# A change to a kernel

A Trainium2 kernel in raw Bass. Each change is traced through the code before it is run; then its result is given, and at the end why.

## The inputs

From the reference program:

~~~python
D_MODEL = 1024
BATCH = 1
SEQ = 1024
DEPTH = 1
GLA_HEADS = 4
GLA_DK = 64
GLA_DV = 128
GLA_GATE_RANK = 16
GLA_GATE_TAU = 16.0
GLA_CHUNK = 64
DIFF_HEADS = 4
DIFF_DH = 64
DIFF_DV = 2 * DIFF_DH
ROPE_THETA = 500000.0
ROPE_DIM = DIFF_DH // 4
Q_BLOCK = 128
NEG_INF = -1e30
GLA_QK_W = GLA_HEADS * GLA_DK
GLA_V_W = GLA_HEADS * GLA_DV
DIFF_QK_W = DIFF_HEADS * 2 * DIFF_DH
DIFF_V_W = DIFF_HEADS * DIFF_DV
IN_SIZES = (GLA_QK_W, GLA_QK_W, GLA_V_W, GLA_V_W, GLA_GATE_RANK,
            DIFF_QK_W, DIFF_QK_W, DIFF_V_W, D_MODEL, D_MODEL)
D_IN = sum(IN_SIZES)
N_GROUPS = 4
EXPERTS_PER_GROUP = 8
N_EXPERTS = N_GROUPS * EXPERTS_PER_GROUP
TOP_K = 2
D_EXPERT = 512
MOE_BLOCK = 128
NORM_EPS = 1e-6
N_MOD = 6
kernel_name = "hybrid_gla_diffattn_hmoe_block"
~~~

The reference program's inputs, by name, type and shape:

~~~text
x: float32 [1, 1024, 1024]
c: float32 [1, 1024]
positions: int32 [1, 1024]
ada_w: float32 [1, 1024, 6144]
ada_b: float32 [1, 6144]
norm1_g: float32 [1, 1024]
norm2_g: float32 [1, 1024]
w_in: float32 [1, 1024, 5136]
gla_alpha_up: float32 [1, 16, 256]
gla_alpha_b: float32 [1, 256]
gla_out_g: float32 [1, 128]
diff_q_g: float32 [1, 64]
diff_k_g: float32 [1, 64]
diff_lq1: float32 [1, 64]
diff_lk1: float32 [1, 64]
diff_lq2: float32 [1, 64]
diff_lk2: float32 [1, 64]
diff_out_g: float32 [1, 128]
w_branch_a: float32 [1, 512, 1024]
w_branch_b: float32 [1, 512, 1024]
w_out: float32 [1, 1024, 1024]
router_group_w: float32 [1, 1024, 4]
router_group_b: float32 [1, 4]
router_expert_w: float32 [1, 1024, 32]
router_expert_b: float32 [1, 32]
expert_w1: float32 [1, 32, 1024, 512]
expert_w3: float32 [1, 32, 1024, 512]
expert_w2: float32 [1, 32, 512, 1024]
~~~

## The kernel

This version passes the check below. Parts that the changes do not touch are left out, as marked.

~~~python
from contextlib import ExitStack
import numpy as np
import concourse.bass as bass
from concourse import mybir
ALU = mybir.AluOpType
ACT = mybir.ActivationFunctionType
AX = mybir.AxisListType
F32 = mybir.dt.float32
BF16 = mybir.dt.bfloat16
I32 = mybir.dt.int32
U32 = mybir.dt.uint32
ds = bass.ds
P = 128
T = 1024
D = 1024
NT = T // P
KT = D // P
NH = 4
DK = 64
DV = 128
HW = NH * DV
RANK = 16
# ... lines 23 to 28 left out
LAMBDA_INIT = 0.8 - 0.6 * float(np.exp(-0.3 * 0))
# ... lines 30 to 74 left out
TWO_PI_HI = 6.28125
TWO_PI_LO = float(2 * np.pi - 6.28125)
# ... lines 77 to 83 stand in the diff
qk_sq qk_sum qk_sd qk_rs qk_scaled rope_in rope_prod rope_done
mods_ps mods_col gates_done qk_tr qT_done kT_done
head_staged scores_ready max_ready nmax_ready exp_done att_r att_nr att_a att_tr aT_done att_o att_o_done
# ... lines 87 to 93 left out
pad_st tab_done
ew_ld0 ew_ld1 ew_ld2 ew_ld3 ew_ld4 ew_ld5 ew_ld6 ew_ld7 ew_ld8 ew_ld9 tis_ready xg_ld0 xg_ld1 m_tr m_evd m_eva m1_mm m_silu m_hh m2_tr m_hhT m2_mm m_wt m_y sc_done
# ... lines 96 to 102 stand in the diff
            return ctx.enter_context(nc.sbuf_tensor(name, shape, dt))
        s = {n: ctx.enter_context(nc.semaphore(n)) for n in SEMS}
        ada_ld = [s["ada_ld0"], s["ada_ld1"], s["ada_ld2"], s["ada_ld3"]]
        x_ld, xh_ld = [s["x_ld0"], s["x_ld1"]], [s["xh_ld0"], s["xh_ld1"]]
# ... lines 107 to 112 left out
        def bank(b, n=1):
            return PS[:, b:b + n, :].rearrange("p b n -> p (b n)")
        R1 = sb("R1", [P, 12288])
        HT = sb("HT", [P, 8192])
        R2 = sb("R2", [P, 8192])
# ... lines 118 to 120 left out
        ident = sb("ident", [P, P])
# ... lines 122 to 126 left out
        onesf = sb("onesf", [P, P])
# ... lines 128 to 130 left out
        gcols = sb("gcols", [P, 20])
# ... lines 132 to 137 left out
        cact = sb("cact", [P, 4, KT])
        S1 = sb("S1", [P, KT])
        A1 = sb("A1", [P, KT])
# ... lines 141 to 148 left out
        att_rc = sb("att_rc", [P, 2, 3])
        sso = sb("sso", [P, 2, NT * NH])
# ... lines 151 to 157 stand in the diff
        wt = sb("wt", [P, 1])
        ovf = sb("ovf", [P, MAXOV + 1], I32)
# ... lines 160 to 180 left out
        aup = small_w[0:RANK + 1, 0:256]
# ... lines 182 to 205 left out
        tie_i = R2[:, 6624:6656].bitcast(I32)
        onesb = R2[:, 6400:6464].bitcast(BF16)
# ... lines 208 to 214 stand in the diff
        choice_b = R2[:, 7168:7296].bitcast(BF16).rearrange("p (t n) -> p t n", n=NE)
        prior_b = R2[:, 7296:7424].bitcast(BF16).rearrange("p (t n) -> p t n", n=NE)
        total_b = R2[:, 6144:6160].bitcast(BF16)
        U = R1[:, :].rearrange("p (t n) -> p t n", t=NT)
        hT = HT[:, :].rearrange("p (k t) -> p k t", k=KT)
        acc = R2[:, 0:6144].rearrange("p (g n) -> p g n", g=3)
        aw = [R4[:, 2048 * i:2048 * (i + 1)] for i in range(4)]
        wring = R3[:, :].rearrange("p (r k n) -> p r k n", r=2, k=KT)
        x_all = R1[:, 0:8192].rearrange("p (t n) -> p t n", t=NT)
# ... lines 224 to 266 left out
        zrow = R2[:, 7168:8192]
        w_in_v = io["w_in"].rearrange("(k p) n -> p k n", p=P)
        ada_v = io["ada_w"].rearrange("(p j) n -> p j n", j=KT)
        x_v = io["x"].rearrange("(t p) n -> t p n", p=P)
        out_v = out.rearrange("(t p) n -> t p n", p=P)
        xn_v = xn_rows.rearrange("(t p) n -> t p n", p=P)
        w1_v = io["expert_w1"].rearrange("e (p k) n -> e p k n", p=P)
        w3_v = io["expert_w3"].rearrange("e (p k) n -> e p k n", p=P)
        w2_v = io["expert_w2"].rearrange("e (p k) n -> e p k n", p=P)
        def vec(name):
            return io[name].rearrange("(a n) -> a n", a=1)
        def wait_apart(e, *waits):
            values = [v if isinstance(v, int) else e.to_reg(v) for _, v in waits]
            e.wait_ge(s["consts_done"], 1)
            for (sem, _), v in zip(waits, values):
                e.wait_ge(sem, v)
        block = ctx.enter_context(nc.Block())
        @block.sync
        def _(sp_):
            e = sp_
            n_small = {"early_ld": 0, "small_ld": 0}
            def small(dst, src, loaded="small_ld"):
                n_small[loaded] += 1
                e.dma_start(dst, src, allow_slow_non_contiguous=True).then_inc(s[loaded], 16)
            def load_ada(g, j, dynamic):
                if dynamic or g * KT + j >= 4:
# ... lines 293 to 300 stand in the diff
                for c in range(2):
# ... lines 302 to 319 stand in the diff
            for j, nm in enumerate(("diff_lq1", "diff_lk1", "diff_lq2", "diff_lk2")):
                small(lq[:, j, :], io[nm].partition_broadcast(P))
            small(rbias[:, 0:NG], io["router_group_b"].partition_broadcast(P))
            small(rbias[:, NG:NR], io["router_expert_b"].partition_broadcast(P))
            small(wr[:, :, 0:NG], io["router_group_w"].rearrange("(p k) n -> p k n", p=P))
            small(wr[:, :, NG:NR], io["router_expert_w"].rearrange("(p k) n -> p k n", p=P))
            small(A2[:, :], io["norm2_g"].rearrange("(p k) -> p k", p=P))
            small(aup[0:RANK, :], io["gla_alpha_up"])
            small(aup[RANK:RANK + 1, :], vec("gla_alpha_b"))
            small(wlr, w_in_v[:, :, O_GLR:O_GLR + RANK])
            assert n_small == {"early_ld": N_EARLY, "small_ld": N_SMALL}
            e.wait_ge(s["w_ld"], 16)
            e.dma_start(wring[:, 1], w_in_v[:, :, O_DK:O_DK + HW]).then_inc(s["w_ld"], 16)
            with e.Fori(1, 3) as g:
                for j in range(KT):
                    load_ada(g, j, True)
            e.wait_ge(s["consts_done"], 1)
            for u in range(2):
                e.dma_start(out_v[NT + u], zrow).then_inc(s["pad_st"], 16)
                e.dma_start(xn_v[NT + u], zrow).then_inc(s["pad_st"], 16)
# ... lines 340 to 366 left out
            e.dma_start(wout, io["w_out"].rearrange("(k p) n -> p k n", p=P)).then_inc(s["wout_ld"], 16)
# ... lines 368 to 370 left out
            for u in range(2):
                e.dma_start(xh[u], x_v[u]).then_inc(xh_ld[u], 16)
# ... lines 373 to 379 left out
            with e.Fori(0, NT // 2 - 1) as i:
                for u in range(2):
# ... lines 382 to 384 left out
                    e.dma_start(xh[u], x_v[2 * i + u + 2]).then_inc(xh_ld[u], 16)
# ... lines 386 to 407 left out
            with e.If(n_ov > 0):
                with e.Fori(0, n_ov) as j:
# ... lines 410 to 416 left out
                e.wait_ge(xn_st[u], 16 + 16 * NT // 2)
            e.wait_ge(s["pad_st"], 64)
# ... lines 419 to 436 stand in the diff
                            base=0, pattern=[[-1, P]], channel_multiplier=1)
            e.affine_select(out=tri[:, :], in_=tri[:, :], compare_op=ALU.is_ge, fill=0.0,
                            base=0, pattern=[[1, P]], channel_multiplier=-1)
            for n in range(NT):
# ... lines 441 to 455 stand in the diff
            def stage_head(h):
# ... lines 457 to 460 left out
            with e.Fori(1, NH) as h:
# ... lines 462 to 468 left out
            with e.Fori(0, NT // 2) as i:
# ... lines 470 to 477 left out
            with e.Fori(1, NT // 2) as i:
# ... lines 479 to 481 left out
            e.wait_ge(s["mo_mm"], 2 * NT)
# ... lines 483 to 495 stand in the diff
                   channel_multiplier=1)
            e.iota(starts_i[:, 0:NB1], pattern=[[P, NB1]], base=0, channel_multiplier=0)
            e.iota(tok1_i[:, 0:2 * NT].rearrange("p (k t) -> p k t", k=2), pattern=[[0, 2], [P, NT]], base=1,
                   channel_multiplier=1)
# ... lines 500 to 506 stand in the diff
            e.tensor_copy(tok1_col, tok1_i[:, 0:2 * NT]).then_inc(s["mask0"], 1)
            e.memset(R2[:, 0:2048], 0.0).then_inc(s["mask0"], 1)
            for u in range(2):
# ... lines 510 to 516 stand in the diff
                e.indirect_dma_start(xg[u], None, xn_rows,
                                     bass.IndirectOffsetOnAxis(tab_tok[:, TURN[n]:TURN[n] + 1], 0),
# ... lines 519 to 543 left out
            with e.If(n_ov > 0):
                with e.Fori(0, n_ov) as j:
# ... lines 546 to 557 left out
        def _(e):
            def mm(o, l, r, a=True, z=True):
# ... lines 560 to 590 stand in the diff
            for j in range(KT):
                mm(bank(0)[:, j:j + 1], acc[:, 1, 1024 + j:2048:KT], onesf[:, 0:1])
            for j in range(KT):
                mm(bank(0)[:, 8 + j:9 + j], acc[:, 2, j:1024:KT], onesf[:, 0:1])
            for b, (g, o) in enumerate(((1, 0), (1, 512), (2, 1024), (2, 1536))):
                last = mm(bank(4 + b), onesf[:, :], acc[:, g, o:o + 512])
            last.then_inc(s["mods_ps"], 1)
            e.wait_ge(s["gates_done"], 1)
            for t in range(NT):
# ... lines 600 to 603 left out
                for h in range(2 * NH):
                    last = nc.tensor.transpose(bank(4 + 2 * (t % 2) + h // NH)[:, (h % NH) * P:(h % NH + 1) * P],
                                               U[:, t, h * P:(h + 1) * P], ident[:, :])
# ... lines 607 to 623 left out
            def attend(h, between):
# ... lines 625 to 639 left out
                def turn(i):
                    e.wait_ge(s["att_a"], h * NT + i + 3)
# ... lines 642 to 645 left out
                    last.then_inc(s["att_tr"], 1)
                def weigh(i):
                    e.wait_ge(s["aT_done"], h * NT + i + 2)
                    e.wait_ge(s["att_o_done"], h * NT + i + 2)
# ... lines 650 to 652 left out
                    last.then_inc(s["att_o"], 1)
# ... lines 654 to 674 left out
            e.wait_ge(s["att_o_done"], 2 + NH * NT)
# ... lines 676 to 806 left out
            def turn_h2(t, u):
# ... lines 808 to 810 left out
                for k in range(KT):
                    last = nc.tensor.transpose(bank(4 + k // 4)[:, (k % 4) * P:(k % 4 + 1) * P],
                                               xn[u][:, k * P:(k + 1) * P], ident[:, :])
# ... lines 814 to 826 left out
            with e.Fori(0, NT // 2 - 1) as i:
                for u in range(2):
                    step(2 * i + u, u)
            step(NT - 2, 0)
# ... lines 831 to 837 stand in the diff
            mm(bank(5)[0:NE, 288:289], total_b, onesb[:, 0:1]).then_inc(s["rt_sums_mm"], 1)
            def first_slots(x):
# ... lines 840 to 842 left out
            e.wait_ge(s["slots_in"], 1)
            first_slots(0).then_inc(s["rt_sums_mm"], 1)
# ... lines 845 to 851 stand in the diff
            mm(bank(6)[:, 96:128], kmat, onehot_e).then_inc(s["rt_sums_mm"], 1)
            def rows_in(n, u, k):
# ... lines 854 to 856 left out
                for j in range(KT):
                    last = nc.tensor.transpose(bank(j // 4)[:, (j % 4) * P:(j % 4 + 1) * P],
                                               xg[u][:, j * P:(j + 1) * P], ident[:, :])
# ... lines 860 to 891 left out
            def slot_tables():
# ... lines 893 to 895 left out
                mm(bank(5)[:, 448:448 + MAXOV + 1], onesf[0:NE, :], ovf_oh[:, 0:MAXOV + 1]).then_inc(s["rt_sums_mm"], 1)
# ... lines 897 to 940 left out
        def _(e):
            def act(o, i, f, **kw):
                return nc.scalar.activation(o, i, f, **kw)
            for sem, n in ((s["h_eva"], 2), (s["proj_free"], 4), (s["exp_done"], 1), (s["aT_done"], 1), (s["gla_qkT"], 1),
                           (s["gla_o_done"], 1), (s["h2_eva"], 1), (s["m_eva"], 1), (s["m_hhT"], 1), (s["scores_ready"], 1),
                           (s["m2_mm"], 1)):
                e.sem_inc(sem, n)
            e.wait_ge(s["c_ld"], 16)
            act(cact[:, 1, :], cact[:, 0, :], ACT.Exp, scale=-1.0).then_inc(s["cact_1"], 1)
            for g in range(2):
                e.wait_ge(x_ld[g], 16)
                if g == 1:
                    e.wait_ge(s["x_sq"], 1)
                for j in range(4):
                    t = 4 * g + j
                    last = act(WK[:, 1024 * j:1024 * (j + 1)], x_all[:, t, :], ACT.Square, accum_out=xstat[:, 0, t:t + 1])
                last.then_inc(s["x_sq"], 1)
# ... lines 958 to 969 stand in the diff
            e.wait_ge(s["rope_arg"], 1)
            act(sincos[:, 0].rearrange("p t f -> p (t f)"), ang[:, 3, :], ACT.Sin)
            act(sincos[:, 1].rearrange("p t f -> p (t f)"), ang[:, 2, :], ACT.Sin).then_inc(s["rope_sin"], 1)
            def read_section(n, col):
                for t in range(NT):
                    e.wait_ge(s["proj_mm"], n * NT + t + 1)
                    act(U[:, t, ds(col, HW)], bank(t % 4), ACT.Copy).then_inc(s["proj_free"], 1)
            with e.Fori(0, 2) as n:
                read_section(n, n * HW)
            with e.Fori(0, NT // 2) as i:
                for u in range(2):
                    t = 2 * i + u
                    e.wait_ge(s["proj_free"], 4 + NT + t + 1)
                    e.wait_ge(s["qk_sum"], t + 1)
                    act(junk[u], U[:, t, 0:1024], ACT.Square).then_inc(s["qk_sq"], 1)
            e.wait_ge(s["qk_sum"], 2 + NT)
            act(ssqk, ssqk, ACT.Sqrt, scale=1.0 / DK, bias=EPS).then_inc(s["qk_sd"], 1)
            read_section(2, 2 * HW)
            e.wait_ge(s["mods_ps"], 1)
            for b in range(4):
                last = act(gate[:, b // 2, (b % 2) * 512:(b % 2 + 1) * 512], bank(4 + b), ACT.Copy)
            last.then_inc(s["gates_done"], 1)
            for t in range(NT):
                e.wait_ge(s["qk_tr"], t + 1)
                act(qT[:, :, t * P:(t + 1) * P], bank(4 + 2 * (t % 2)).rearrange("p (h t) -> p h t", h=NH),
                    ACT.Copy, scale=gcols[:, 16:17]).then_inc(s["qT_done"], 1)
            e.wait_ge(s["qT_done"], NT)
            act(qs, qT[:, 0, :], ACT.Copy).then_inc(s["head_staged"], 1)
            def attend(h, between):
                def exps(i):
                    e.wait_ge(s["nmax_ready"], h * NT + i + 1)
                    e.wait_ge(s["att_a"], h * NT + i + 1)
                    for c in range(2):
                        last = act(E[:, i % 2, c, 0:(i + 1) * P], bank(2 * c, 2)[:, 0:(i + 1) * P], ACT.Exp,
                                   scale=DK ** -0.5, bias=att_nm[:, i % 2, c:c + 1],
# ... lines 1005 to 1007 left out
                for i in range(NT):
                    if i + 1 < NT:
                        exps(i + 1)
                    e.wait_ge(s["att_tr"], h * NT + i + 3)
                    e.wait_ge(s["att_o"], h * NT + i + 1)
                    act(attnT[i % 2][:, 0:(i + 1) * P], bank(4, 2)[:, 0:(i + 1) * P], ACT.Copy).then_inc(s["aT_done"], 1)
                    between(i)
            def glr_read(i):
                if i % 4 == 3:
                    e.wait_ge(s["glr_mm"], i // 4 + 1)
                    e.wait_ge(s["alr_ones"], 1)
                    act(alrT[0:RANK, (i // 4) * 512:(i // 4 + 1) * 512], bank(7)[0:RANK, :], ACT.Copy).then_inc(s["glr_done"], 1)
            def section_read(n, i, dst):
                e.wait_ge(s["proj_mm"], n * NT + i + 1)
                act(dst, bank(7), ACT.Copy).then_inc(s["proj_free"], 1)
# ... lines 1023 to 1025 left out
            def section_and_square(h, i, dst):
                section_read(h + 2, i, dst)
                e.wait_ge(s["att_o_done"], h * NT + i - NT + 3)
# ... lines 1029 to 1033 left out
            e.wait_ge(s["att_o_done"], 2 + NH * NT)
# ... lines 1035 to 1038 left out
            act(sso[:, 0, :], sso[:, 0, :], ACT.Sqrt, scale=1.0 / DV, bias=EPS).then_inc(s["out_sd"], 1)
# ... lines 1040 to 1042 left out
            act(sp, sp, ACT.Exp, scale=-1.0).then_inc(s["z_step"], 1)
            e.wait_ge(s["z_step"], 3)
            act(sp, sp, ACT.Ln, bias=1.0).then_inc(s["z_step"], 1)
# ... lines 1046 to 1050 left out
            for t in range(NT):
                e.wait_ge(s["ob_tr"], t + 1)
                act(obT[:, :, t * P:(t + 1) * P], bank(4 + t % 2).rearrange("p (h t) -> p h t", h=NH),
                    ACT.Copy, scale=gcols[:, 19:20]).then_inc(s["obT_done"], 1)
# ... lines 1055 to 1058 left out
            act(R2[:, 4096:6144], bank(0, 4), ACT.Exp, scale=-1.0).then_inc(s["eb_done"], 1)
            e.wait_ge(s["dec_mm"], 1)
            act(dec[:, :], bank(7)[:, 0:4 * NT], ACT.Exp).then_inc(s["dec_done"], 1)
            def gla_read(t, u):
                e.wait_ge(s["gla_tr"], t + 1)
                e.wait_ge(s["gla_o"], t + 1)
                act(qkT[u].rearrange("p x t -> p (x t)"), bank(0), ACT.Copy).then_inc(s["gla_qkT"], 1)
# ... lines 1066 to 1092 left out
            act(sso[:, 1, :], sso[:, 1, :], ACT.Sqrt, scale=1.0 / DV, bias=EPS).then_inc(s["out_sd"], 1)
            act(U[:, :, 0:HW], U[:, :, 0:HW], ACT.Silu).then_inc(s["oa_silu"], 1)
            for t in range(NT):
                e.wait_ge(s["oa_tr"], t + 1)
                act(oaT[:, :, t * P:(t + 1) * P], bank(4 * (t % 2)).rearrange("p (h t) -> p h t", h=NH),
                    ACT.Copy, scale=gcols[:, 18:19]).then_inc(s["oaT_done"], 1)
# ... lines 1099 to 1104 left out
            with e.Fori(0, NT // 2) as i:
                for u in range(2):
# ... lines 1107 to 1114 left out
                    act(stat[:, 3, u:u + 1], stat[:, 2, u:u + 1], ACT.Sqrt, scale=1.0 / D, bias=stat[:, 1, u:u + 1]).then_inc(s["x1_sd"], 1)
                    e.wait_ge(s["x1_rs"], 2 * t + 2)
                    act(xn[u][:, 512:D].rearrange("p (k q) -> p q k", k=4), xh[u].rearrange("p (q k) -> p q k", k=KT)[:, :, 4:KT],
                        ACT.Copy, scale=stat[:, 2, u:u + 1]).then_inc(s["xn2_ready"], 1)
                    e.wait_ge(s["h2_tr"], t + 3)
                    for k in range(4):
                        last = act(h2T[u][:, 4 + k, :], bank(5)[:, k * P:(k + 1) * P], ACT.Identity,
                                   scale=A2[:, 4 + k:5 + k], bias=S2[:, 4 + k:5 + k])
# ... lines 1123 to 1127 left out
            def rows_read(n, u):
                e.wait_ge(s["m_tr"], n + 3)
                for k in range(4):
                    last = act(xT[u][:, 4 + k, :], bank(1)[:, k * P:(k + 1) * P], ACT.Identity,
                               scale=A2[:, 4 + k:5 + k], bias=S2[:, 4 + k:5 + k])
# ... lines 1133 to 1137 left out
            def hh_read(n):
                e.wait_ge(s["m2_tr"], n + 2)
                e.wait_ge(s["m2_mm"], n + 1)
                act(hhT.rearrange("p k t -> p (k t)"), bank(4), ACT.Copy).then_inc(s["m_hhT"], 1)
# ... lines 1142 to 1152 left out
            with e.If(n_ov > 0):
                with e.Fori(0, n_ov) as j:
# ... lines 1155 to 1158 left out
        def _(e):
            v = nc.vector
            def tt(o, a, b, op):
                return v.tensor_tensor(o, a, b, op)
            def tsc(o, a, c1, op0, c2=None, op1=None):
                if op1 is None:
                    return v.tensor_scalar(o, a, c1, None, op0)
                return v.tensor_scalar(o, a, c1, c2, op0, op1)
            def stt(o, a, c, b, op0, op1):
# ... lines 1168 to 1221 stand in the diff
                                              scale=1.0, scalar=0.0, op0=ALU.mult, op1=ALU.add,
                                              accum_out=lam[:, j:j + 1])
# ... lines 1224 to 1227 left out
            tsc(lam[:, 4:5], lam[:, 5:6], -LAMBDA_INIT, ALU.add).then_inc(s["lam_done"], 1)
            n_rope = [0]
            def rope(ins):
                n_rope[0] += 1
                ins.then_inc(s["rope_step"], 1)
                e.wait_ge(s["rope_step"], n_rope[0])
            def wrapped(x, tmp):
                for op, lim, turn in ((ALU.is_gt, PI, -2 * np.pi), (ALU.is_lt, -PI, 2 * np.pi)):
                    rope(tsc(tmp, x, lim, op, float(turn), ALU.mult))
                    rope(tt(x, x, tmp, ALU.add))
                rope(tsc(x, x, PI, ALU.min, -PI, ALU.max))
            rope(v.tensor_copy(posf[:, :], pos[:, :]))
            angv = ang[:, 0, :].rearrange("p (t f) -> p t f", f=HALF)
            for f in range(HALF):
                last = tsc(angv[:, :, f], posf[:, :], INV_FREQ[f], ALU.mult)
            rope(last)
            rope(tsc(angi, ang[:, 0, :], float(1 / (2 * np.pi)), ALU.mult))
# ... lines 1245 to 1250 left out
            e.sem_inc(s["rope_arg"], 1)
# ... lines 1252 to 1254 left out
            with e.Fori(0, NT // 2) as i:
                for u in range(2):
                    t = 2 * i + u
                    e.wait_ge(s["qk_sq"], t + 1)
                    v.tensor_reduce(ssqk[:, ds(t * 16, 16)], junk[u].rearrange("p (c d) -> p c d", d=DK),
                                    AX.X, ALU.add).then_inc(s["qk_sum"], 1)
# ... lines 1261 to 1263 left out
            e.wait_ge(s["rope_sin"], 1)
# ... lines 1265 to 1284 left out
            stt(A2[:, :], bank(0)[:, KT:2 * KT], 1.0, A2[:, :], ALU.add, ALU.mult).then_inc(s["mods_col"], 1)
            e.wait_ge(s["pad_st"], 64)
            for t in range(NT):
                e.wait_ge(s["qk_tr"], t + 1)
                tsc(kT[:, :, t * P:(t + 1) * P], bank(5 + 2 * (t % 2)).rearrange("p (h t) -> p h t", h=NH),
                    gcols[:, 17:18], ALU.mult).then_inc(s["kT_done"], 1)
# ... lines 1291 to 1294 left out
            with e.Fori(0, NH) as h:
                def row_max(i):
# ... lines 1297 to 1299 left out
                    tsc(att_nm[:, i % 2, :], att_mx[:, i % 2, :], -DK ** -0.5, ALU.mult).then_inc(s["nmax_ready"], 1)
                def combine(i):
                    n = (i + 1) * P
                    e.wait_ge(s["exp_done"], h * NT + i + 2)
                    e.wait_ge(s["att_o_done"], h * NT + i + 1)
# ... lines 1305 to 1309 left out
                    e.wait_ge(s["att_tr"], h * NT + i + 1)
                    stt(attn[i % 2][:, 0:n], E[:, i % 2, 1, 0:n], att_rc[:, i % 2, 2:3], E[:, i % 2, 0, 0:n],
                        ALU.mult, ALU.add).then_inc(s["att_a"], 1)
                def finish(i):
                    e.wait_ge(s["att_o"], h * NT + i + 3)
                    tsc(qT[:, ds(h, 1), i * P:(i + 1) * P].rearrange("p o d -> p (o d)"), bank(6)[:, 0:DV], att_rc[:, i % 2, 0:1], ALU.mult).then_inc(s["att_o_done"], 1)
# ... lines 1316 to 1332 left out
            stt(sp, bank(0, 4), 0.0, sp, ALU.min, ALU.subtract).then_inc(s["g_done"], 1)
# ... lines 1334 to 1340 left out
            def gla_state(t, u):
                v.tensor_copy(dcur[:, u, :], dec[:, ds(t * 4, 4)]).then_inc(s["gla_dec"], 1)
# ... lines 1343 to 1418 left out
            def residual(t):
# ... lines 1420 to 1431 left out
                tsc(stat[:, 1, u:u + 1], stat[:, 0, u:u + 1], 1.0 / D, ALU.mult, EPS, ALU.add).then_inc(s["x1_rs"], 1)
# ... lines 1433 to 1478 left out
            f = slice(FIXED[0], FIXED[-1] + 1, EPG)
            rt(stt(r1.rearrange("p x t -> p t x"), rank[:, :, f], 1.0, choice_b[:, :, f], ALU.add, ALU.mult))
# ... lines 1481 to 1483 left out
            def first_table(x0, n):
                a = tk[:, 0:n, 0]
                rt(v.tensor_copy(tk[:, 0:n, 0:2], bank(4)[:, 2 * x0:2 * (x0 + n)].rearrange("p (x y) -> p x y", y=2)))
                rt(stt(a, tk[:, 0:n, 1], float(P), a, ALU.mult, ALU.add))
                rt(stt(tk2[:, 0:n], a, 0.0, pad1[:, x0:x0 + n], ALU.is_equal, ALU.mult))
                stt(tab_tok[:, x0:x0 + n], tk2[:, 0:n], -1.0, a, ALU.add, ALU.add).then_inc(s["tab_done"], 1)
            first_onehot(0).then_inc(s["slots_in"], 1)
            rt(stt(key_r, bank(5)[0:NE, 256:288], float(NE), tie_e[0:NE, :], ALU.mult, ALU.add))
# ... lines 1492 to 1498 stand in the diff
            first_onehot(2).then_inc(s["slots_in"], 1)
            rt(tsc(onehot_e, iota_e[0:NE, :], order, ALU.is_equal))
            rt(tsc(bend, order, -float(R_MID), ALU.add, 0.0, ALU.max))
            rt(tsc(base, order, -float(R_LOW), ALU.add, 0.0, ALU.max))
            rt(tt(bend, bend, base, ALU.add))
            rt(stt(base, order, float(P // G), bend, ALU.mult, ALU.subtract))
            rt(tsc(base, base, float(G), ALU.mult))
            rt(tsc(cap, order, float(R_MID), ALU.is_ge))
            rt(stt(cap, order, float(R_LOW), cap, ALU.is_ge, ALU.add))
            rt(tsc(cap, cap, -float(G), ALU.mult, float(P), ALU.add))
# ... lines 1509 to 1511 left out
            rt(tsc(cmp, thr128[0:NE, :], over, ALU.is_lt))
            rt(v.tensor_reduce(extra, cmp, AX.X, ALU.add))
            rt(tt(dl, cap, base, ALU.add))
            rt(tsc(dl, dl, -1.0, ALU.mult, float(NB * P), ALU.add))
            rt(tsc(e128, extra, float(P), ALU.mult))
            rt(tsc(late, earl, e128, ALU.mult))
            tsc(row3[:, 0, :], ident[0:NE, 0:NE], cap, ALU.mult)
            tsc(row3[:, 1, :], ident[0:NE, 0:NE], base, ALU.mult)
            stt(row3[:, 2, :], ident[0:NE, 0:NE], dl, late, ALU.mult, ALU.add).then_inc(s["slots_in"], 1)
# ... lines 1521 to 1589 left out
            def weighted(n, u):
# ... lines 1591 to 1593 left out
                stt(yb[u], bank(6, 2), tab_w[:, TURN[n]:TURN[n] + 1], gate[:, 1, :], ALU.mult, ALU.mult).then_inc(s["m_y"], 1)
# ... lines 1595 to 1613 left out
            with e.If(n_ov > 0):
                with e.Fori(0, n_ov) as j:
# ... lines 1616 to 1621 left out
                    stt(yb[0], bank(6, 2), wt[:, 0:1], gate[:, 1, :], ALU.mult, ALU.mult).then_inc(s["m_y"], 1)
# ... lines 1623 to 1626 left out
def kernel(**inputs):
# ... lines 1628 to 1630 left out
    arrays, io = {}, {}
    for name in _INS:
        a = np.ascontiguousarray(inputs[name])[0]
        arrays[f"in_{name}"] = a
        io[name] = nc.dram_tensor(f"in_{name}", a.shape, mybir.dt.from_np(a.dtype), kind="ExternalInput").ap()
# ... lines 1636 to 1639 left out
~~~

## The check

Each version is built for the chip and then run in the instruction-level simulator with its race detector on. The run must end, and the outputs must be finite and agree with the reference within bounds. A version can fail by a data race, a semaphore race, a deadlock, NaN or inf, wrong values, a read of memory that it has not written, or a refusal by the build. The simulator fills memory that was never written with NaN and refuses most reads of bytes that still belong to an earlier tile. The race detector takes semaphore waits and drains, with what follows from them, as order. Queue order serves between TensorE's matmuls and transposes, except in the row-tile case below; on another engine it does not order a compute instruction's write after an earlier compute instruction's read, whatever the distance. It also counts as data races, when nothing orders them, two engines on one PSUM bank and 32-partition quadrant, reads included; two matmuls from different row tiles of one tiling mode into one bank and quadrant; and two Pool instructions in which different Q7 cores both read or both write the same 16 partitions, the cores being counted from each operand's start partition. A wait on an engine's compute instruction covers its earlier compute instructions. Most reads of SBUF or PSUM bytes last written under another tensor's name are refused, padding included.

## Change 1, to the kernel above

~~~diff
--- before.py
+++ after.py
@@ -77,7 +77,7 @@
 PI = 3.14159
 SEMS = """
 c_ld early_ld small_ld fills_done consts_done mask0 ada_ld0 ada_ld1 ada_ld2 ada_ld3 ada_done
-cact_1 rows_tr rows_cols mod1_ps mod1_done rope_step rope_arg rope_sin
+cact_1 rows_tr mod1_ps mod1_done rope_step rope_arg rope_sin
 lam_done
 x_ld0 x_ld1 x_sq x_sd x_rs x_norm x_tr h_evd h_eva
 w_ld proj_mm proj_free
@@ -96,7 +96,7 @@
 ovf_ready
 """.split()
 N_EARLY = 8
-N_SMALL = 15
+N_SMALL = 16
 def build(nc, io, out):
     with ExitStack() as ctx:
         def sb(name, shape, dt=F32):
@@ -151,7 +151,7 @@
         xstat = sso[:, 1, 0:2 * NT].rearrange("p (x t) -> p x t", x=2)
         dec = sb("dec", [P, NT * 4])
         dcur = sb("dcur", [P, 2, 4])
-        iota_m, tie_c = dec, dcur[:, 0, 0:1]
+        iota_m, tie_c, bcols = dec, dcur[:, 0, 0:1], dec[:, 0:2 * KT]
         wts = sb("wts", [P, 2 * NT])
         tig = sb("tig", [P, 1], I32)
         tis = sb("tis", [P, 1], I32)
@@ -208,7 +208,7 @@
         before = R2[:, 6464:6528].bitcast(BF16)
         angi = R2[:, 6528:6592].bitcast(I32)
         lq = R2[:, 6656:6912].rearrange("p (x n) -> p x n", x=4)
-        rows = R2[0:20, 6912:7040]
+        rows = R2[0:36, 6912:7040]
         sincos = R2[:, 7040:7168].rearrange("p (x t f) -> p x t f", x=2, t=NT)
         ssqk = WK[:, 768:896]
         rqk = WK[:, 896:1024].rearrange("p (t c) -> p t c", t=NT)
@@ -293,8 +293,10 @@
                     e.wait_ge(s["ada_done"], g * KT + j - 3)
                 e.dma_start(aw[j % 4], ada_v[:, j, ds(g * 2048, 2048)]).then_inc(ada_ld[j % 4], 16)
             e.dma_start(cact[:, 0, :], io["c"].rearrange("(p j) -> p j", j=KT)).then_inc(s["c_ld"], 16)
-            load_ada(0, 0, False)
-            load_ada(0, 1, False)
+            def load_x(g):
+                e.dma_start(x_all[:, 4 * g:4 * g + 4, :],
+                            x_v[4 * g:4 * g + 4].rearrange("t p n -> p t n")).then_inc(x_ld[g], 16)
+            load_x(0)
             e.wait_ge(s["fills_done"], 1)
             small(rows[0:8, :], io["norm1_g"].rearrange("(k p) -> k p", p=P), "early_ld")
             for r, nm in ((16, "diff_q_g"), (17, "diff_k_g")):
@@ -302,18 +304,15 @@
                     small(rows[r:r + 1, c * DK + ROPE:(c + 1) * DK], vec(nm)[:, ROPE:DK], "early_ld")
             small(rows[18:19, :], vec("gla_out_g"), "early_ld")
             small(rows[19:20, :], vec("diff_out_g"), "early_ld")
-            e.wait_ge(s["fills_done"], 2)
-            small(acc[0:1, :, :], vec("ada_b").rearrange("a (g n) -> a g n", g=3), "early_ld")
-            def load_x(g):
-                e.dma_start(x_all[:, 4 * g:4 * g + 4, :],
-                            x_v[4 * g:4 * g + 4].rearrange("t p n -> p t n")).then_inc(x_ld[g], 16)
-            for j in range(2, KT - 2):
-                load_ada(0, j, False)
-            load_x(0)
-            for j in range(KT - 2, KT):
+            small(rows[20:36, :], io["ada_b"][0:2048].rearrange("(f p) -> f p", p=P), "early_ld")
+            for j in range(2):
                 load_ada(0, j, False)
             load_x(1)
+            for j in range(2, KT):
+                load_ada(0, j, False)
             e.dma_start(wring[:, 0], w_in_v[:, :, O_DQ:O_DQ + HW]).then_inc(s["w_ld"], 16)
+            e.wait_ge(s["fills_done"], 2)
+            small(acc[0:1, 1:3, :], vec("ada_b")[:, 2048:6144].rearrange("a (g n) -> a g n", g=2))
             small(pos[:, :], io["positions"].rearrange("(t p) -> p t", p=P))
             small(gpre[:, 0, :], io["diff_q_g"][0:ROPE].partition_broadcast(P))
             small(gpre[:, 1, :], io["diff_k_g"][0:ROPE].partition_broadcast(P))
@@ -419,18 +418,17 @@
             e.wait_ge(s["sc_done"], 16 * SEG_END[NB - 1])
         @block.gpsimd
         def _(e):
-            e.memset(rows, 1.0)
-            e.memset(aup, 0.0).then_inc(s["fills_done"], 1)
-            e.memset(R2[:, 0:6144], 0.0).then_inc(s["fills_done"], 1)
-            e.memset(zrow, 0.0)
+            e.memset(rows, 1.0).then_inc(s["fills_done"], 1)
+            e.memset(aup, 0.0).then_inc(s["mask0"], 1)
             e.memset(ident[:, :], 0.0)
             e.memset(causal_neg[:, :], 0.0)
             e.memset(tri[:, :], 1.0 / TAU)
             e.memset(blk[:, :], 0.0)
             e.memset(onesf[:, :], 1.0)
+            e.memset(zrow, 0.0)
             e.iota(tie_i, pattern=[[-1, NE]], base=NE - 1, channel_multiplier=0)
             e.iota(iota_i, pattern=[[1, NE]], base=0, channel_multiplier=0).then_inc(s["mask0"], 1)
-            e.wait_ge(s["mask0"], 1)
+            e.wait_ge(s["mask0"], 2)
             e.affine_select(out=ident[:, :], in_=ident[:, :], compare_op=ALU.not_equal, fill=1.0,
                             base=0, pattern=[[-1, P]], channel_multiplier=1)
             e.affine_select(out=causal_neg[:, :], in_=causal_neg[:, :], compare_op=ALU.is_ge, fill=NEG,
@@ -441,15 +439,15 @@
                 e.memset(thr128[:, n:n + 1], float(P * n))
             e.tensor_copy(iota_e[:, :], iota_i)
             e.tensor_copy(tie_e[:, :], tie_i).then_inc(s["mask0"], 1)
-            e.wait_ge(s["mask0"], 2)
+            e.wait_ge(s["mask0"], 3)
             e.memset(tri[0:CH, CH:P], 0.0)
             e.memset(blk[0:CH, 0:CH], 1.0 / TAU)
             for i, ex in enumerate(FIXED):
                 e.memset(tie_e[:, ex:ex + 1], float((len(FIXED) - i) << 17))
             e.tensor_copy(identb[:, :], ident[:, :]).then_inc(s["mask0"], 1)
-            e.wait_ge(s["mask0"], 3)
+            e.wait_ge(s["mask0"], 4)
             e.memset(blk[CH:P, CH:P], 1.0 / TAU).then_inc(s["mask0"], 1)
-            e.wait_ge(s["mask0"], 4)
+            e.wait_ge(s["mask0"], 5)
             e.tensor_sub(suf[:, :], blk[:, :], tri[:, :]).then_inc(s["consts_done"], 1)
             e.wait_ge(s["qT_done"], NT)
             e.wait_ge(s["kT_done"], NT)
@@ -483,13 +481,13 @@
             e.memset(onesb, 1.0)
             e.memset(before, 1.0)
             e.memset(earl, 1.0).then_inc(s["mask0"], 1)
-            e.wait_ge(s["mask0"], 5)
+            e.wait_ge(s["mask0"], 6)
             e.affine_select(out=before, in_=before, compare_op=ALU.is_gt, fill=0.0,
                             base=0, pattern=[[1, P]], channel_multiplier=-1)
             e.iota(slot1_i, pattern=[[1, P]], base=1, channel_multiplier=0)
             e.iota(tokc_i[:, 0:NT], pattern=[[0, NT]], base=1, channel_multiplier=1)
             e.iota(tokc_i[:, NT:2 * NT], pattern=[[1, NT]], base=0, channel_multiplier=0).then_inc(s["mask0"], 1)
-            e.wait_ge(s["mask0"], 6)
+            e.wait_ge(s["mask0"], 7)
             e.tensor_copy(slot1, slot1_i)
             e.tensor_copy(tokc.rearrange("p x t -> p (x t)"), tokc_i[:, 0:2 * NT]).then_inc(s["mask0"], 1)
             e.iota(pad1_i[:, 0:NB1].rearrange("p (b u) -> p b u", u=2), pattern=[[0, NB1 // 2], [P, 2]], base=T + 1,
@@ -500,7 +498,7 @@
             e.affine_select(out=earl, in_=earl, compare_op=ALU.is_gt, fill=0.0,
                             base=0, pattern=[[1, NE]], channel_multiplier=-1)
             e.iota(kmat_i, pattern=[[0, P]], base=0, channel_multiplier=1).then_inc(s["mask0"], 1)
-            e.wait_ge(s["mask0"], 8)
+            e.wait_ge(s["mask0"], 9)
             e.tensor_copy(pad1, pad1_i[:, 0:NBLK])
             e.tensor_copy(kmat, kmat_i[0:NE, :])
             e.tensor_copy(starts, starts_i[:, 0:NB1])
@@ -510,7 +508,7 @@
                 e.wait_ge(x1_st[u], 16 * NT // 2)
                 e.wait_ge(xn_st[u], 16 + 16 * NT // 2)
             e.wait_ge(s["pad_st"], 64)
-            e.wait_ge(s["mask0"], 10)
+            e.wait_ge(s["mask0"], 11)
             def gather(n, u):
                 if n >= 2:
                     e.wait_ge(s["m_tr"], n + 1)
@@ -560,31 +558,32 @@
                 return nc.tensor.matmul(o, l, r, start=a, stop=z)
             e.wait_ge(s["early_ld"], 16 * N_EARLY)
             e.wait_ge(s["consts_done"], 1)
-            nc.tensor.transpose(bank(0)[:, 0:20], rows, ident[0:20, 0:20]).then_inc(s["rows_tr"], 1)
-            e.wait_ge(s["ada_done"], KT)
-            for j in range(2 * KT):
-                last = mm(bank(1)[:, j:j + 1], acc[:, 0, j * P:(j + 1) * P], onesf[:, 0:1])
-            last.then_inc(s["mod1_ps"], 1)
+            nc.tensor.transpose(bank(0)[:, 0:36], rows, ident[0:36, 0:36]).then_inc(s["rows_tr"], 1)
             for t in range(NT):
                 e.wait_ge(s["x_norm"], t + 1)
-                e.wait_ge(s["h_evd"], t + 1)
                 e.wait_ge(s["h_eva"], t + 1)
                 for k in range(KT):
                     last = nc.tensor.transpose(bank(4 + 2 * (t % 2) + k // 4)[:, (k % 4) * P:(k % 4 + 1) * P],
                                                x_all[:, t, k * P:(k + 1) * P], ident[:, :])
                 last.then_inc(s["x_tr"], 1)
-            e.wait_ge(s["small_ld"], 16 * N_SMALL)
-            e.wait_ge(s["h_evd"], 2 + NT)
-            e.wait_ge(s["h_eva"], 2 + NT)
-            def project(n):
+            e.wait_ge(s["ada_done"], KT)
+            for j in range(2 * KT):
+                last = mm(bank(1)[:, j:j + 1], acc[:, 0, j * P:(j + 1) * P], onesf[:, 0:1])
+            last.then_inc(s["mod1_ps"], 1)
+            def project(n, first=False):
                 e.wait_ge(s["w_ld"], 16 * (n + 1))
                 for t in range(NT):
+                    if first and t % 4 == 0:
+                        e.wait_ge(s["h_evd"], 1 + t // 4)
+                        e.wait_ge(s["h_eva"], 3 + NT + t // 4)
                     e.wait_ge(s["proj_free"], n * NT + t + 1)
                     for k in range(KT):
                         last = mm(bank(t % 4), hT[:, k, t * P:(t + 1) * P], wring[:, n % 2, k, :],
                                   k == 0, k == KT - 1)
                     last.then_inc(s["proj_mm"], 1)
-            with e.Fori(0, 3) as n:
+            project(0, True)
+            e.wait_ge(s["small_ld"], 16 * N_SMALL)
+            with e.Fori(1, 3) as n:
                 project(n)
             e.wait_ge(s["ada_done"], 3 * KT)
             e.wait_ge(s["proj_free"], 4 + 3 * NT)
@@ -831,7 +830,7 @@
             turn_h2(NT - 1, 1)
             route(NT - 1, 1)
             e.wait_ge(s["rt_m"], 1)
-            e.wait_ge(s["mask0"], 7)
+            e.wait_ge(s["mask0"], 8)
             mm(bank(5)[:, 0:256], before, choice_b.rearrange("p t e -> p (t e)"), True, False)
             mm(bank(5)[:, 0:256], onesb, prior_b.rearrange("p t e -> p (t e)"), False, True)
             mm(bank(5)[:, 256:288], onesb, total_b)
@@ -845,7 +844,7 @@
             e.wait_ge(s["slots_in"], 2)
             first_slots(1)
             first_slots(2).then_inc(s["rt_sums_mm"], 1)
-            e.wait_ge(s["mask0"], 9)
+            e.wait_ge(s["mask0"], 10)
             e.wait_ge(s["slots_in"], 3)
             mm(bank(6)[:, 0:96], onesf[0:NE, :], row3.rearrange("p x e -> p (x e)"))
             mm(bank(6)[0:NE, 128:129], earl, extra)
@@ -958,12 +957,16 @@
                 e.wait_ge(s["x_sq"], g + 1)
                 act(xstat[:, 1, 4 * g:4 * g + 4], xstat[:, 0, 4 * g:4 * g + 4], ACT.Sqrt, scale=1.0 / D,
                     bias=EPS).then_inc(s["x_sd"], 1)
-            e.wait_ge(s["mod1_done"], 1)
             for t in range(NT):
                 e.wait_ge(s["x_tr"], t + 1)
-                for k in range(4):
-                    last = act(hT[:, 4 + k, t * P:(t + 1) * P], bank(5 + 2 * (t % 2))[:, k * P:(k + 1) * P], ACT.Identity,
-                               scale=A1[:, 4 + k:5 + k], bias=S1[:, 4 + k:5 + k])
+                act(hT[:, :, t * P:(t + 1) * P], bank(4 + 2 * (t % 2), 2).rearrange("p (k q) -> p k q", k=KT),
+                    ACT.Copy).then_inc(s["h_eva"], 1)
+            e.wait_ge(s["mod1_done"], 2)
+            e.wait_ge(s["h_eva"], 2 + NT)
+            for half in range(2):
+                c = slice(half * 512, (half + 1) * 512)
+                for k in range(5, KT):
+                    last = act(hT[:, k, c], hT[:, k, c], ACT.Identity, scale=A1[:, k:k + 1], bias=S1[:, k:k + 1])
                 last.then_inc(s["h_eva"], 1)
             e.wait_ge(s["lam_done"], 1)
             act(lam[:, 2:4], lam[:, 0:2], ACT.Exp).then_inc(s["lam_done"], 1)
@@ -1168,54 +1171,58 @@
                 return v.scalar_tensor_tensor(out=o, in0=a, scalar=c, in1=b, op0=op0, op1=op1)
             def spread(a, shape):
                 return a.to_broadcast(shape)
-            for sem, n in ((s["h_evd"], 2), (s["qk_sum"], 2), (s["att_a"], 2), (s["att_o"], 2), (s["att_tr"], 2), (s["att_o_done"], 2),
+            for sem, n in ((s["qk_sum"], 2), (s["att_a"], 2), (s["att_o"], 2), (s["att_tr"], 2), (s["att_o_done"], 2),
                            (s["oa_sum"], 2), (s["gla_sc"], 2), (s["gla_o"], 2), (s["gla_out_state"], 1),
                            (s["g_free"], 4), (s["mo_gated"], 4), (s["h2_tr"], 2), (s["h2_evd"], 1), (s["rt_mm"], 2),
                            (s["rt_done"], 1), (s["m_tr"], 2), (s["m_evd"], 1), (s["m_hh"], 1), (s["m2_tr"], 1),
                            (s["m_y"], 1), (xn_st[0], 16), (xn_st[1], 16)):
                 e.sem_inc(sem, n)
+            v.memset(acc[:, 1:3, :], 0.0).then_inc(s["fills_done"], 1)
             e.wait_ge(s["cact_1"], 1)
             tsc(cact[:, 2, :], cact[:, 1, :], 1.0, ALU.add).then_inc(s["cact_1"], 1)
             e.wait_ge(s["cact_1"], 2)
             v.reciprocal(cact[:, 1, :], cact[:, 2, :]).then_inc(s["cact_1"], 1)
             e.wait_ge(s["cact_1"], 3)
             tt(cact[:, 3, :], cact[:, 0, :], cact[:, 1, :], ALU.mult).then_inc(s["cact_1"], 1)
-            e.wait_ge(s["rows_tr"], 1)
-            v.tensor_copy(gcols[:, 0:19], bank(0)[:, 0:19])
-            tsc(gcols[:, 19:20], bank(0)[:, 19:20], 1.0 - LAMBDA_INIT, ALU.mult).then_inc(s["rows_cols"], 1)
             def ada(g, j):
                 n = g * KT + j
                 e.wait_ge(ada_ld[j % 4], 16 * (2 * g + j // 4 + 1))
                 e.wait_ge(s["ada_done"], n)
                 stt(acc[:, g, :], aw[j % 4], cact[:, 3, j:j + 1], acc[:, g, :], ALU.mult, ALU.add).then_inc(s["ada_done"], 1)
-            e.wait_ge(s["early_ld"], 16 * N_EARLY)
-            e.wait_ge(s["fills_done"], 2)
             e.wait_ge(s["cact_1"], 4)
-            for j in range(KT):
-                ada(0, j)
+            e.wait_ge(ada_ld[0], 16)
+            tsc(acc[:, 0, :], aw[0], cact[:, 3, 0:1], ALU.mult).then_inc(s["ada_done"], 1)
+            ada(0, 1)
+            e.wait_ge(s["rows_tr"], 1)
+            v.tensor_copy(gcols[:, 0:19], bank(0)[:, 0:19])
+            tsc(gcols[:, 19:20], bank(0)[:, 19:20], 1.0 - LAMBDA_INIT, ALU.mult)
+            v.tensor_copy(bcols[:, 0:KT], bank(0)[:, 20:20 + KT])
+            tsc(bcols[:, KT:2 * KT], bank(0)[:, 20 + KT:36], 1.0, ALU.add).then_inc(s["rows_tr"], 1)
             def normalise(g):
                 e.wait_ge(s["x_sd"], g + 1)
                 v.reciprocal(xstat[:, 0, 4 * g:4 * g + 4], xstat[:, 1, 4 * g:4 * g + 4]).then_inc(s["x_rs"], 1)
                 e.wait_ge(s["x_rs"], g + 1)
                 for t in range(4 * g, 4 * g + 4):
                     tsc(x_all[:, t, :], x_all[:, t, :], xstat[:, 0, t:t + 1], ALU.mult).then_inc(s["x_norm"], 1)
-            def modulate(t):
-                e.wait_ge(s["x_tr"], t + 1)
-                for k in range(4):
-                    last = tsc(hT[:, k, t * P:(t + 1) * P], bank(4 + 2 * (t % 2))[:, k * P:(k + 1) * P],
-                               A1[:, k:k + 1], ALU.mult, S1[:, k:k + 1], ALU.add)
+            normalise(0)
+            ada(0, 2)
+            ada(0, 3)
+            normalise(1)
+            for j in range(4, KT):
+                ada(0, j)
+            e.wait_ge(s["mod1_ps"], 1)
+            e.wait_ge(s["rows_tr"], 2)
+            tt(S1[:, :], bank(1)[:, 0:KT], bcols[:, 0:KT], ALU.add)
+            tt(A1[:, :], bank(1)[:, KT:2 * KT], bcols[:, KT:2 * KT], ALU.add).then_inc(s["mod1_done"], 1)
+            e.wait_ge(s["mod1_done"], 1)
+            tt(A1[:, :], A1[:, :], gcols[:, 0:KT], ALU.mult).then_inc(s["mod1_done"], 1)
+            e.wait_ge(s["mod1_done"], 2)
+            e.wait_ge(s["h_eva"], 2 + NT)
+            for half in range(2):
+                c = slice(half * 512, (half + 1) * 512)
+                for k in range(5):
+                    last = tsc(hT[:, k, c], hT[:, k, c], A1[:, k:k + 1], ALU.mult, S1[:, k:k + 1], ALU.add)
                 last.then_inc(s["h_evd"], 1)
-            normalise(0)
-            e.wait_ge(s["mod1_ps"], 1)
-            e.wait_ge(s["rows_cols"], 1)
-            v.tensor_copy(S1[:, :], bank(1)[:, 0:KT])
-            stt(A1[:, :], bank(1)[:, KT:2 * KT], 1.0, gcols[:, 0:KT], ALU.add, ALU.mult).then_inc(s["mod1_done"], 1)
-            e.wait_ge(s["mod1_done"], 1)
-            modulate(0)
-            modulate(1)
-            normalise(1)
-            for t in range(2, NT):
-                modulate(t)
             e.wait_ge(s["small_ld"], 16 * N_SMALL)
             for j in range(2):
                 last = v.tensor_tensor_reduce(out=junk[1][:, j * DK:(j + 1) * DK], in0=lq[:, 2 * j, :], in1=lq[:, 2 * j + 1, :],
@@ -1492,7 +1499,7 @@
             rt(stt(key_c, bank(5)[0:NE, 288:289], float(NE), tie_c[0:NE, :], ALU.mult, ALU.add))
             rt(tsc(sq, key_r, key_c, ALU.is_gt))
             rt(v.tensor_reduce(order, sq, AX.X, ALU.add))
-            e.wait_ge(s["mask0"], 9)
+            e.wait_ge(s["mask0"], 10)
             e.wait_ge(s["rt_sums_mm"], 2)
             first_table(0, 1)
             first_onehot(1)
~~~

### Trace

1. The diff, hunk by hunk.
 - SEMS loses `rows_cols`; `N_SMALL` goes from 15 to 16.
 - `bcols` is named as `dec[:, 0:16]`; `rows` grows from 20 to 36 partitions of R2 columns 6912:7040.
 - SP: x half 0 is loaded ahead of the rows and ada loads, 16 bias rows go to `rows[20:36]`, the ada loads move, and `acc[0:1, 1:3]` gets its bias after `fills_done` 2.
 - Pool: the `rows` memset increments `fills_done`, the `aup` memset increments `mask0`, the acc memset is gone, and later `mask0` waits rise by one.
 - PE: 36-column transpose in bank 0, x transposes before the mod1 matmuls in bank 1, `project(0, True)` peeled, two `mask0` waits raised.
 - ACT: copies banks 4 to 7 into hT, then scales k = 5..7 in place.
 - DVE: memset of `acc[:, 1:3]` incrementing `fills_done`, first ada as a product, `bcols`, S1 and A1 sums, in-place scaling of k = 0..4, one `mask0` wait raised.

2. Load counts. Early: norm1_g 1, the r/c pairs 4, gla_out_g 1, diff_out_g 1, bias rows 1, so 8 = `N_EARLY`. Small: acc 1, pos 1, gpre 2, lq 4, rbias 2, wr 2, A2 1, aup 2, wlr 1, so 16 = `N_SMALL`. The assert on both counts holds.

3. Shapes and meaning of the bias. `ada_b[0:2048]` as "(f p) -> f p" is 16 by 128, matching `rows[20:36]`. After the transpose, bank(0)[p, 20+j] is ada_b[128j+p]. The matmul gives bank(1)[p, j] as the sum over acc column 128j+p, the same index. S1 is matmul plus bias; A1 is (matmul + 1 + bias) times gcols 0:8. That agrees with the old `ALU.add, ALU.mult` form, where the bias lay in acc partition 0. Each `tt` has one PSUM operand, which the Trainium skill allows on VectorE. The values close.

4. `fills_done`. Who increments it? Pool: `e.memset(rows, 1.0).then_inc(s["fills_done"], 1)`. DVE: `v.memset(acc[:, 1:3, :], 0.0).then_inc(s["fills_done"], 1)`. SP first does `e.wait_ge(s["fills_done"], 1)` and then writes `rows[0:8]` and the other rows. Before the change both increments came from Pool, with the rows memset ahead of the first, so value 1 covered it. Now either engine can supply value 1.

5. Does anything order the two increments? Pool's memset is its first instruction and has no wait. DVE's memset follows only `sem_inc` lines, with no wait on Pool. Pool's first printed waits are on its own `mask0`. DVE's first wait, on `cact_1`, comes after the memset. So no edge runs either way. If DVE's increment arrives first, SP passes with the rows memset unfinished, and the memset can overwrite loaded gain or bias rows with 1.0.

6. Could length settle it? The Pool memset covers 128 elements per partition and the DVE one 4096, so Pool probably finishes first. That is timing only, not an order. The wait at 1 can be met by two unordered increments on different engines. The wait at 2 needs both and is sound.

7. `mask0`. All printed increments stay on Pool: aup 1, iota 2, tie_e 3, identb 4, blk 5, earl 6, tokc_i 7, tokc 8, kmat 9, tok1_col 10, R2 clear 11. The waits 2, 3, 4, 5, 6, 7, 9, 11 on Pool, 8 and 10 on PE, and 10 on DVE follow that shift.

8. The aup memset no longer increments `fills_done`. Is the aup load after it? For j = 7 SP waits `ada_done` 4. DVE makes the third ada only after `rows_tr` 1, whose transpose follows `consts_done`, and Pool reached that through its `mask0` waits. The aup load comes later on SP, so this closes. There is no cycle either: the early loads behind `rows_tr` are issued before any ada load.

9. `h_eva` on PE. Initial 2; t = 0 and 1 pass at 1 and 2; t = 2 needs 3, the copy of t = 0 out of banks 4 and 5; t = 7 needs 8, the copy of t = 5 out of banks 6 and 7. After eight copies the value is 10, where ACT and DVE wait. The half increments give 11 and 12, equal to PE's `3 + NT + t // 4`. `h_evd` starts at 0, rises to 1 and 2, and is awaited as `1 + t // 4`. In-place scaling is split 0..4 on DVE and 5..7 on ACT, which is disjoint.

10. Banks 0 and 1. DVE reads bank 0 after `rows_tr` 1 and bank 1 after `mod1_ps` 1. PE writes them again in `project` only after `h_evd` 1, a later DVE completion, which covers those reads. `rows_tr` rises to 2 by DVE only after DVE has waited for PE's 1, so that shared semaphore is ordered, unlike `fills_done`.

11. `bcols` and S1/A1. DVE waits `rows_tr` 2 before reading `bcols` and gcols, `mod1_done` 1 before reading A1, and ACT waits `mod1_done` 2. The printed later write of `dec`, ACT's Exp, comes after ACT's `mod1_done` wait, so after the `bcols` reads. The acc bias load waits `fills_done` 2, after the DVE memset; DVE waits `small_ld` before the lambda work, which stands ahead of the later ada groups if those follow in the left-out lines.

12. Weighing. The arithmetic, counts, banks and hT handshakes close. The fault is `fills_done` at 1: Pool and DVE increment it with no order between them, and SP's wait for 1 can be met by either. It stands at the kernel's start on every schedule. A data race on `rows` is its consequence only when DVE's increment wins. The forecast is a semaphore race.

Verdict before the run: it fails with a semaphore race (chance of passing: 5 in 100).

### Result

The version failed with a semaphore race.

~~~text
SemaphoreRace: DVE (I-8328) increments semaphore 103:fills_done from 1 to 2 and is not ordered after SP (I-55)'s wait for it >= 1, which can be met by Pool (I-1700) (incremented it to 1) and also by this update: on hardware the wait may pass after either.
~~~

## Trying a fix

Step 5 found this fault: DVE (I-8328) is the memset of `acc[:, 1:3, :]`, Pool (I-1700) the `rows` memset, and SP (I-55) the wait at 1. A repair can stop DVE meeting that wait; its own semaphore adds no wait between the engines.

~~~diff
--- before.py
+++ after.py
@@ -78,5 +78,5 @@
 SEMS = """
 c_ld early_ld small_ld fills_done consts_done mask0 ada_ld0 ada_ld1 ada_ld2 ada_ld3 ada_done
-cact_1 rows_tr mod1_ps mod1_done rope_step rope_arg rope_sin
+cact_1 rows_tr acc_filled mod1_ps mod1_done rope_step rope_arg rope_sin
 lam_done
 x_ld0 x_ld1 x_sq x_sd x_rs x_norm x_tr h_evd h_eva
@@ -312,5 +312,5 @@
                 load_ada(0, j, False)
             e.dma_start(wring[:, 0], w_in_v[:, :, O_DQ:O_DQ + HW]).then_inc(s["w_ld"], 16)
-            e.wait_ge(s["fills_done"], 2)
+            e.wait_ge(s["acc_filled"], 1)
             small(acc[0:1, 1:3, :], vec("ada_b")[:, 2048:6144].rearrange("a (g n) -> a g n", g=2))
             small(pos[:, :], io["positions"].rearrange("(t p) -> p t", p=P))
@@ -1178,5 +1178,5 @@
                            (s["m_y"], 1), (xn_st[0], 16), (xn_st[1], 16)):
                 e.sem_inc(sem, n)
-            v.memset(acc[:, 1:3, :], 0.0).then_inc(s["fills_done"], 1)
+            v.memset(acc[:, 1:3, :], 0.0).then_inc(s["acc_filled"], 1)
             e.wait_ge(s["cact_1"], 1)
             tsc(cact[:, 2, :], cact[:, 1, :], 1.0, ALU.add).then_inc(s["cact_1"], 1)
~~~

`fills_done` now rises only by the Pool memset of `rows`, and `acc_filled` only by the DVE memset, so each SP wait has one producer. The new name takes the place that `rows_cols` gave up, so the semaphore count is that of the passing version. The waits add no cycle, since the DVE memset waits for nothing. What remains is a second fault that the early stop hid, perhaps in left-out lines that reuse `dec`; the printed handshakes show none. Chance of passing: 88 in 100.

The patched version passed the check.

The run confirms that a separate `acc_filled` cures the fault and that no second one was hidden; the patched version was not run on a chip. SP's wait at 1 on `fills_done` now has Pool's `rows` memset alone behind it, and the acc bias load still waits for DVE's memset. No wait was added between Pool and DVE, and nothing of the change was given up.

## Why change 1 failed

A wait for at least 1 proves a fill done only if no increment that does not cover the fill can meet it first. An increment that the wait did not count is safe when it is ordered after the wait, or after the increments that the wait counted; DVE's was ordered after neither. Before the change Pool made both increments in turn, so the second could not come without the first.

On a chip, a DVE increment arriving first would let Pool's memset overwrite gain and bias rows with 1.0. The Trainium skill calls the engines unsynchronised; Pool's 128 elements per partition against DVE's 4096 make that order unlikely (not run).

The trace in hindsight. The forecast was right. Steps 4 and 5 decided it, and step 6 rightly refused to let memset length stand as order.

Recounted, the numbers hold: 8 early and 16 small loads; `mask0` reaches 11; `h_eva` runs 2, 10, 11, 12. One sentence of step 3 is too wide: "Each `tt` has one PSUM operand" fits the two sums, but the third `tt`, which multiplies A1 by gcols, reads SBUF only. Nothing in the verdict rests on it.

Step 11 made the order of the later ada groups conditional on left-out lines. The patched version leaves the `bcols`, `rows_tr`, `h_eva` and `h_evd` lines as they were and passed, which agrees with the closures of steps 9 to 11. Step 11's acc closure used `fills_done` 2; in the patched version `acc_filled` 1 gives that order.

To carry over. When a fill moves to another engine but keeps its semaphore, check each lower wait on that semaphore: where every increment is 1, as here, an increment that the wait does not count must be ordered after the wait or after the increments that it counts. Where either engine's increment can meet the wait first, the wait proves neither fill done.
